# A change to a kernel

A Trainium2 kernel in Tile for eight cores. Each change is traced through the code before it is run; then its result is given, and at the end why.

## The inputs

From the reference program:

~~~python
D_MODEL = 1024
BATCH = 1
SEQ = 512
DEPTH = 2
N_MIXERS = 2
N_SSD = (DEPTH + 1) // 2
N_GMLP = DEPTH // 2
SSD_EXPAND = 2
SSD_INNER = SSD_EXPAND * D_MODEL
SSD_HEADDIM = 64
SSD_HEADS = SSD_INNER // SSD_HEADDIM
SSD_GROUPS = 8
SSD_STATE = 128
SSD_CONV_DIM = SSD_INNER + 2 * SSD_GROUPS * SSD_STATE
SSD_IN_DIM = 2 * SSD_INNER + 2 * SSD_GROUPS * SSD_STATE + SSD_HEADS
CONV_K = 4
CHUNK = 128
DT_MIN = 0.001
DT_MAX = 0.1
GMLP_INNER = 2 * D_MODEL
GMLP_GROUPS = 16
GMLP_GROUP_DIM = GMLP_INNER // GMLP_GROUPS
GMLP_CHUNK = 128
FFN_DIM = int(math.ceil((8 * D_MODEL / 3) / 256) * 256)
PLE_DIM = 256
RMS_EPS = 1e-6
LN_EPS = 1e-5
kernel_name = 'hybrid_ssd_gmlp_trunk'
_first_inputs = setup_float32
_narrow_inputs = setup_float32
~~~

The reference program's inputs, by name, type and shape, before any split over the cores:

~~~text
x: bfloat16 [1, 512, 1024]
p: bfloat16 [2, 1, 512, 256]
norm_mix: bfloat16 [2, 1024]
norm_ffn: bfloat16 [2, 1024]
ssd_w_in: bfloat16 [1, 1024, 6176]
ssd_conv_w: bfloat16 [1, 4, 4096]
ssd_conv_b: bfloat16 [1, 4096]
ssd_dt_bias: bfloat16 [1, 32]
ssd_a_log: bfloat16 [1, 32]
ssd_d: bfloat16 [1, 32]
ssd_norm_w: bfloat16 [1, 2048]
ssd_w_out: bfloat16 [1, 2048, 1024]
gmlp_w_in: bfloat16 [1, 1024, 4096]
gmlp_b_in: bfloat16 [1, 4096]
gmlp_ln_w: bfloat16 [1, 2048]
gmlp_ln_b: bfloat16 [1, 2048]
gmlp_w_s: bfloat16 [1, 16, 128, 128]
gmlp_b_s: bfloat16 [1, 16, 128]
gmlp_w_out: bfloat16 [1, 2048, 1024]
ffn_w_gate: bfloat16 [2, 1024, 2816]
ffn_w_up: bfloat16 [2, 1024, 2816]
ffn_w_down: bfloat16 [2, 2816, 1024]
ple_w_proj: bfloat16 [2, 256, 1024]
ple_norm: bfloat16 [2, 1024]
ple_gate_norm: bfloat16 [2, 1024]
ple_w_gate: bfloat16 [2, 1024, 1024]
final_norm: bfloat16 [1024]
~~~

## The kernel

This version passes the check below. Parts that the changes do not touch are left out, as marked.

~~~python
from concourse import mybir
import concourse.bass as bass
BF = mybir.dt.bfloat16
HF = mybir.dt.float16
F32 = mybir.dt.float32
ALU = mybir.AluOpType
ACT = mybir.ActivationFunctionType
# ... lines 8 to 14 stand in the diff
        "ssd_a_log": (None, W8),
        "ssd_d": (None, W8),
        "ssd_norm_w": (None, W8),
        "ssd_w_out": (None, W8, None),
        "gmlp_ln_w": (None, W8),
        "gmlp_ln_b": (None, W8),
        "gmlp_w_s": (None, W8, None, None),
        "gmlp_b_s": (None, W8, None),
        "gmlp_w_out": (None, W8, None),
        "ffn_w_gate": (None, None, W8),
        "ffn_w_up": (None, None, W8),
        "ffn_w_down": (None, W8, None),
    }
def kernel(tc, ins, outs):
# ... lines 29 to 35 stand in the diff
            earlier.ins.name,
            mybir.DependencyInfo(mybir.DependencyClass.Sync, mybir.DependencyReason.DATA),
            reason="issue order",
# ... lines 39 to 55 stand in the diff
            return pools[-1].tile(shape, dt, name=name)
        def et(shape, dt=BF, name=None):
            return ep.tile(shape, dt, name=name)
        def pt(shape, dt=F32, tag="a", name="pa"):
            return ps.tile(shape, dt, tag=tag, name=name, bufs={"a": 4, "t": 2, "s": 2}[tag])
        xr = et([128, 4, 1024], name="xr")
# ... lines 62 to 64 left out
        S.dma_start(out=vr0[:], in_=r2(ins["norm_mix"][0:1, :]))
        nc.sync.dma_start(out=xr[:, 0:2, :], in_=xin[:, 0:2, :])
        onesf = ct([128, 128], name="onesf")
# ... lines 68 to 70 left out
        ident = ct([128, 128], name="ident")
        P.affine_select(out=ident[:], in_=onesf[:], pattern=[[-1, 128]], compare_op=ALU.is_equal, fill=0.0, base=0, channel_multiplier=1)
        w_in = ins["ssd_w_in"][0]
        pid = nc.sync.partition_id()
# ... lines 75 to 87 left out
        P.dma_start(out=hv[:, 0, :], in_=ins["ssd_dt_bias"][0:1, :].to_broadcast((128, 4)))
        P.dma_start(out=hv[:, 1, :], in_=ins["ssd_a_log"][0:1, :].to_broadcast((128, 4)))
        vr1 = ct([22, 128], name="vr1")
# ... lines 91 to 93 left out
        P.dma_start(out=vr1[8:12, :], in_=cw[:, bass.ds(gpid * 128 + 2048, 128)])
        P.dma_start(out=vr1[12:16, :], in_=cw[:, bass.ds(gpid * 128 + 3072, 128)])
        P.dma_start(out=vr1[16:18, :], in_=r2(ins["ssd_conv_b"][:, bass.ds(gpid * 256, 256)]))
        P.dma_start(out=vr1[18:19, :], in_=ins["ssd_conv_b"][:, bass.ds(gpid * 128 + 2048, 128)])
        P.dma_start(out=vr1[19:20, :], in_=ins["ssd_conv_b"][:, bass.ds(gpid * 128 + 3072, 128)])
        P.dma_start(out=vr1[20:22, :], in_=r2(ins["ssd_norm_w"]))
        P.dma_start(out=hv[:, 2, :], in_=ins["ssd_d"][0:1, :].to_broadcast((128, 4)))
        tri = ct([128, 128], name="tri")
        P.affine_select(out=tri[:], in_=onesf[:], pattern=[[1, 128]], compare_op=ALU.is_ge, fill=0.0, base=0, channel_multiplier=-1)
        stri = ct([128, 128], name="stri")
        P.affine_select(out=stri[:], in_=onesf[:], pattern=[[-1, 128]], compare_op=ALU.is_gt, fill=0.0, base=0, channel_multiplier=1)
        mhalf = ct([128, 64], F32, name="mhalf")
        V.memset(mhalf[:], -0.5)
        def rsqrt(dst, src):
            p, n = src.shape
            P.tensor_tensor(dst, src, mhalf[0:p, 0:n], ALU.pow)
        xo = et([64, 1024], name="xo")
        po = et([64, 2, 256], name="po")
        vr2 = ct([68, 128], name="vr2")
        def late_rows():
            for j in range(4):
                P.dma_start(out=xo[16 * j : 16 * j + 16, :], in_=ins["x"][0][bass.ds(gpid * 16 + 128 * j, 16), :])
            P.dma_start(out=vr2[0:8, :], in_=r2(ins["norm_mix"][1:2, :]))
            P.dma_start(out=vr2[8:24, :], in_=r2(ins["norm_ffn"]))
            P.dma_start(out=vr2[24:40, :], in_=r2(ins["ple_norm"]))
            P.dma_start(out=vr2[40:56, :], in_=r2(ins["ple_gate_norm"]))
            P.dma_start(out=vr2[56:64, :], in_=ins["final_norm"][:].rearrange("(k c) -> k c", c=128))
            P.dma_start(out=vr2[64:66, :], in_=r2(ins["gmlp_b_in"][:, bass.ds(gpid * 256, 256)]))
            P.dma_start(out=vr2[66:68, :], in_=r2(ins["gmlp_ln_w"]))
            for j in range(4):
                P.dma_start(out=po[16 * j : 16 * j + 16, :, :], in_=ins["p"][:, 0, bass.ds(gpid * 16 + 128 * j, 16), :].rearrange("l t d -> t l d"))
        wo = et([128, 2, 1024], name="wo")
        nc.sync.dma_start(out=wo[:], in_=ins["ssd_w_out"][0].rearrange("(m p) c -> p m c", p=128))
        wg, wu, wd, wpg, wpp = [], [], [], [], []
        def load_ffn(l):
            g = ct([128, 8, 352], name=f"wg{l}")
            d1 = nc.sync.dma_start(out=g[:], in_=ins["ffn_w_gate"][l].rearrange("(k p) c -> p k c", p=128))
            u = ct([128, 8, 352], name=f"wu{l}")
            nc.sync.dma_start(out=u[:], in_=ins["ffn_w_up"][l].rearrange("(k p) c -> p k c", p=128))
            d = ct([128, 3, 1024], name=f"wd{l}")
            nc.sync.dma_start(out=d[:, 0:2, :], in_=ins["ffn_w_down"][l][0:256, :].rearrange("(k p) c -> p k c", p=128))
            nc.sync.dma_start(out=d[0:96, 2, :], in_=ins["ffn_w_down"][l][256:352, :])
            wg.append(g), wu.append(u), wd.append(d)
        def load_ple(l):
            pp = ct([128, 2, 1024], name=f"wpp{l}")
            nc.sync.dma_start(out=pp[:], in_=ins["ple_w_proj"][l].rearrange("(k p) c -> p k c", p=128))
            pg = ct([128, 8, 1024], name=f"wpg{l}")
# ... lines 141 to 152 stand in the diff
        nc.sync.dma_start(out=bvv[:], in_=ins["gmlp_b_in"][:, bass.ds(pid * 256 + 2048, 256)])
        bsr = ct([1, 2, 128], name="bsr")
# ... lines 155 to 177 stand in the diff
                sem = sems.pop(0)
                inc = cc.remote_dma_broadcast_einops(dst, src, remote_sem=sem, **kw)
                cc.wait_inc(sem, inc, acquire=[dst])
            pwm = pt([128, 256], F32, "s", "pss")
            for i in range(14):
                T.matmul(pwm[:], onesf[:], warm[:], start=True, stop=True)
# ... lines 184 to 187 left out
            vec1 = ct([128, 22], F32, name="vec1")
            vec = ct([128, 68], F32, name="vec")
            nmix = [nm0[:], vec[:, 0:8]]
            nffn = [vec[:, 8:16], vec[:, 16:24]]
            nple = [vec[:, 24:32], vec[:, 32:40]]
            nplg = [vec[:, 40:48], vec[:, 48:56]]
            nfin = vec[:, 56:64]
            def vecs(dst, src):
                n = dst.shape[1]
                pv = pt([128, n], BF, "t", "pt")
                T.transpose(pv[:], src[:], ident[0:n, 0:n])
                V.tensor_copy(dst[:], pv[:])
            identf = ct([128, 128], F32, name="identf")
# ... lines 201 to 203 left out
            hnT = et([128, 8, 512], HF, name="hnT")
            pre = et([128, 4, 515], HF, name="pre")
            V.memset(pre[:, :, 0:3], 0.0)
            rsb = et([128, 512], F32, name="rsb")
            ssx = ct([128, 4], F32, name="ssx")
            rsx = ct([128, 4], F32, name="rsx")
            def x_half(q):
                for j in (2 * q, 2 * q + 1):
                    sqx = wk.tile([128, 1024], BF, name="sqx")
                    if j % 2 == 0:
# ... lines 214 to 232 stand in the diff
                        if kk == 0:
# ... lines 234 to 246 stand in the diff
                        ident[:].rearrange("p (h c) -> p h c", c=64),
                        hv[:, 2, 2 * m : 2 * m + 2].unsqueeze(2).to_broadcast((128, 2, 64)),
                        ALU.mult,
                    )
            dt = ct([128, 4, 4], F32, name="dt")
            dab = ct([128, 4, 4], name="dab")
            sm = ct([128, 4, 12], F32, name="sm")
            Lm = et([128, 4, 512], name="Lm")
            bc4 = lambda a: a.unsqueeze(1).to_broadcast((128, 2, 4))
            def decay(q):
                sl = slice(2 * q, 2 * q + 2)
                pd = pt([128, 2, 4], F32, "s", "pss")
                for jj in range(2):
                    j = 2 * q + jj
                    for k in range(8):
                        T.matmul(pd[:, jj, :], hnT[:, k, 128 * j : 128 * j + 128], wdt[:, k, :], start=k == 0, stop=k == 7)
                v = wk.tile([128, 2, 4], F32, name="dtv")
                na = wk.tile([128, 2, 4], F32, name="dtn")
                V.tensor_tensor(v[:], pd[:], rsx[:, sl].unsqueeze(2).to_broadcast((128, 2, 4)), ALU.mult)
                V.tensor_tensor(v[:], v[:], bc4(hv[:, 0, :]), ALU.add)
                V.scalar_tensor_tensor(na[:], v[:], -1.0, v[:], ALU.mult, ALU.min)
                S.activation(na[:], na[:], ACT.Exp)
# ... lines 269 to 280 stand in the diff
                    V.tensor_tensor(
                        rh[:],
                        tri[:].unsqueeze(1).to_broadcast((128, 4, 128)),
# ... lines 284 to 292 stand in the diff
            h = ct([128, 8, 64], F32, name="h")
            pT = ct([128, 4, 64], name="pT")
            def own_rows():
                px = pt([128, 8, 64], BF, "t", "pt")
                for o in range(8):
                    T.transpose(px[:, o, :], xo[:, 128 * o : 128 * o + 128], ident[0:64, 0:64])
                V.tensor_copy(h[:], px[:])
                px = pt([128, 4, 64], BF, "t", "pt")
                for l in range(2):
                    for k in range(2):
                        T.transpose(px[:, 2 * l + k, :], po[:, l, 128 * k : 128 * k + 128], ident[0:64, 0:64])
                V.tensor_copy(pT[:], px[:])
            xbc = et([128, 4, 512], HF, name="xbc")
# ... lines 306 to 319 stand in the diff
                    pp = pt([128, N])
# ... lines 321 to 332 stand in the diff
                cs = slice(128 * j, 128 * j + 128)
                B, C = xbc[:, 2, cs], xbc[:, 3, cs]
                ptk = pt([128, 384], HF, "t", "pt")
                for c in range(3):
                    T.transpose(ptk[:, 128 * c : 128 * c + 128], xbc[:, c, cs], identh[:])
                pcb = pt([128, 128], F32, "s", "pss")
                T.matmul(pcb[:], B, C, start=True, stop=True)
                cbm = wk.tile([128, 128], BF, name="cbm")
                V.tensor_tensor(cbm[:], pcb[:], tri[:], ALU.mult)
                wm = wk.tile([128, 4, 128], BF, name="wm")
                V.tensor_tensor(wm[:], Lm[:, j, :].rearrange("p (h l) -> p h l", l=128), cbm[:].unsqueeze(1).to_broadcast((128, 4, 128)), ALU.mult)
                xd = wk.tile([128, 256], BF, name="xd")
                V.tensor_tensor(h4(xd[:]), h4(ptk[:, 0:256]), hb(dt[:, j, :]), ALU.mult)
                xe = wk.tile([128, 256], BF, name="xe")
# ... lines 347 to 352 stand in the diff
                    for hh in (2 * m, 2 * m + 1):
                        T.matmul(py[:, 64 * hh : 64 * hh + 64], wm[:, hh, :], xd[:, 64 * hh : 64 * hh + 64], start=False, stop=True, skip_group_check=True)
                if j > 0:
                    pyo = pt([128, 256])
                    T.matmul(pyo[:], C, st[:, j, :], start=True, stop=True)
                if j < 3:
                    pst = pt([128, 256])
                    T.matmul(pst[:], bt[:], xe[:], start=True, stop=True)
                    if j == 0:
                        V.tensor_copy(st[:, 1, :], pst[:])
                    else:
# ... lines 364 to 369 stand in the diff
                    V.tensor_tensor(h4(y1[:]), h4(pyo[:]), hb(sm[:, j, 0:4]), ALU.mult)
                    V.tensor_tensor(y1[:], y1[:], py[:], ALU.add)
                    V.tensor_tensor(g[:], y1[:], sz[:, j, :], ALU.mult)
                else:
                    V.tensor_tensor(g[:], py[:], sz[:, j, :], ALU.mult)
                gs = wk.tile([128, 256], BF, name="gs")
                ss = wk.tile([128, 1], F32, name="gss")
                S.activation(gs[:], g[:], ACT.Square, accum_out=ss[:])
                V.tensor_scalar(ss[:], ss[:], 1.0 / 256, 1e-5, ALU.mult, ALU.add)
# ... lines 379 to 417 stand in the diff
                    T.matmul(pn[:], sq[:, o, :], onesf[:, 0:1], start=o == 0, stop=o == 7)
                rs = wk.tile([nt, 1], F32, name="nrs")
# ... lines 420 to 461 stand in the diff
                for o in range(8):
                    for k in range(2):
# ... lines 464 to 504 stand in the diff
                rws = wk.tile([1, 2, 2, 128], BF, name="rws")
                rwf = wk.tile([1, 2, 128], F32, name="rwf")
# ... lines 507 to 512 stand in the diff
                    T.matmul(pc[:, g, :], lnbr[:, gs], rws[:, 0, g, :], start=True, stop=False)
# ... lines 514 to 586 stand in the diff
                    pf = pt([16, 512])
                    for o in range(4):
                        T.matmul(pf[:, 128 * o : 128 * o + 128], hw[:, 4 * i + o, :], identf[:], start=True, stop=True)
                    if i:
# ... lines 591 to 653 stand in the diff
~~~

## The check

Each version is built for the chip and then run in the instruction-level simulator with its race detector on. The run must end, and the outputs must be finite and agree with the reference within bounds. A version can fail by a data race, a semaphore race, a deadlock, NaN or inf, wrong values, a read of memory that it has not written, or a refusal by the build. The simulator fills memory that was never written with NaN and refuses most reads of bytes that still belong to an earlier tile. Tile gives a tile its slot at its first write; tiles of one tag take their slots in the order in which the code first writes them, while other ready work may be reordered; a deadlock over slots is found when the kernel is built.

## Change 1, to the kernel above

~~~diff
--- before.py
+++ after.py
@@ -8,7 +8,36 @@
 AX = mybir.AxisListType
 G = [list(range(8))]
 W8 = ("core_a", "core_b", "hbm")
-PARTS = [(0, 1), (1, 1), (2, 1), (3, 1)]
+NP = 4
+BUFS = {"esq": 1, "ew": 1, "rws": 1, "rwf": 1, "a2s": 3, "hns": 4, "nsq": 4, "nhw": 3, "nrs": 4, "hg": 3, "pth": 3, "pbase": 3, "sg": 3}
+SSD_TILES = ("sqx", "rh", "dtv", "dtn", "cbm", "wm", "xd", "xe", "bt", "sd", "g", "y1", "gs", "gss", "gn")
+class Steps:
+    def __init__(self):
+        self.now, self.live, self.done = 0.0, [], {}
+    def add(self, gen, prio):
+        self.live.append([gen, prio, self.now, None])
+    def fire(self, name, lat=0.0):
+        self.done[name] = self.now + lat
+    def run(self):
+        while self.live:
+            for th in self.live:
+                if th[3] is not None and th[3] in self.done:
+                    th[2], th[3] = max(th[2], self.done[th[3]]), None
+            free = [th for th in self.live if th[3] is None]
+            self.now = max(self.now, min(th[2] for th in free))
+            th = min((th for th in free if th[2] <= self.now), key=lambda th: (th[1], th[2]))
+            try:
+                r = next(th[0])
+            except StopIteration:
+                self.live.remove(th)
+                continue
+            if isinstance(r, str):
+                th[3] = r
+                continue
+            self.now += r[0]
+            th[2] = self.now + r[1]
+            if len(r) > 2:
+                th[1] = r[2]
 def input_shard_spec():
     return {
         "ssd_dt_bias": (None, W8),
@@ -29,7 +58,6 @@
     nc = tc.nc
     V, S, P, T = nc.vector, nc.scalar, nc.gpsimd, nc.tensor
     out = outs[0]
-    NP = len(PARTS)
     def dep(later, earlier):
         tc.add_manual_dep(
             later.ins,
@@ -39,17 +67,17 @@
         )
     with (
         tc.sbuf_pool(name="const", bufs=1) as cp,
-        tc.sbuf_pool(name="common", bufs=2) as common,
+        tc.sbuf_pool(name="common", bufs=3) as common,
         tc.psum_pool(name="ps", bufs=1) as ps,
     ):
         pools = [cp]
+        late_cm = []
         tmp_cm = tc.sbuf_pool(name="tmp0", bufs=2)
-        tmps = [tmp_cm.__enter__()]
+        tmp0 = tmp_cm.__enter__()
         class wk:
             @staticmethod
             def tile(shape, dt, name):
-                pool = common if name in ("a2s", "nsq", "nhw", "nrs", "hns") else tmps[-1]
-                return pool.tile(shape, dt, name=name)
+                return (tmp0 if name in SSD_TILES else common).tile(shape, dt, name=name, bufs=BUFS.get(name, 2))
         early_cm = tc.sbuf_pool(name="early", bufs=1)
         ep = early_cm.__enter__()
         def ct(shape, dt=BF, name=None):
@@ -141,12 +169,17 @@
             for q in range(2):
                 nc.sync.dma_start(out=pg[:, 4 * q : 4 * q + 4, :], in_=ins["ple_w_gate"][l].rearrange("(k p) c -> p k c", p=128)[:, 4 * q : 4 * q + 4, :])
             wpp.append(pp), wpg.append(pg)
+        def load_gmlp():
+            wgi = ct([128, 8, 512], name="wgi")
+            gin = ins["gmlp_w_in"][0]
+            nc.sync.dma_start(out=wgi[:, :, 256:512], in_=gin[:, bass.ds(pid * 256 + 2048, 256)].rearrange("(k p) c -> p k c", p=128))
+            nc.sync.dma_start(out=wgi[:, :, 0:256], in_=gin[:, bass.ds(pid * 256, 256)].rearrange("(k p) c -> p k c", p=128))
+            wgo = ct([128, 2, 1024], name="wgo")
+            nc.sync.dma_start(out=wgo[:], in_=ins["gmlp_w_out"][0].rearrange("(m p) c -> p m c", p=128))
+            return wgi, wgo
+        gw = []
         load_ffn(0)
         load_ple(0)
-        wgi = ct([128, 8, 512], name="wgi")
-        gin = ins["gmlp_w_in"][0]
-        nc.sync.dma_start(out=wgi[:, :, 256:512], in_=gin[:, bass.ds(pid * 256 + 2048, 256)].rearrange("(k p) c -> p k c", p=128))
-        nc.sync.dma_start(out=wgi[:, :, 0:256], in_=gin[:, bass.ds(pid * 256, 256)].rearrange("(k p) c -> p k c", p=128))
         wsn = ct([128, 2, 128], name="wsn")
         nc.sync.dma_start(out=wsn[:], in_=ins["gmlp_w_s"][0].rearrange("g t s -> t g s"))
         bvv = ct([1, 256], name="bvv")
@@ -155,23 +188,19 @@
         nc.sync.dma_start(out=bsr[:], in_=ins["gmlp_b_s"][:])
         lnbr = ct([1, 256], name="lnbr")
         nc.sync.dma_start(out=lnbr[:], in_=ins["gmlp_ln_b"][:])
-        wgo = ct([128, 2, 1024], name="wgo")
-        nc.sync.dma_start(out=wgo[:], in_=ins["gmlp_w_out"][0].rearrange("(m p) c -> p m c", p=128))
         a2a_d, ag_d, st_d, fin_d = {}, {}, {}, {}
         shared = []
-        fin = ct([64, 8, 1024], name="fin")
-        for q, (j0, nj) in enumerate(PARTS):
-            nt = 16 * nj
+        for q in range(NP):
             for s in range(4):
                 if s < 2:
-                    a2a_d[s, q] = ct([128, 8, 8 * nt], HF if s == 0 else BF, name=f"a2a{s}_{q}")
-                    ag_d[s, q] = ct([128, 8, 8, nt], HF, name=f"ag{s}_{q}")
+                    a2a_d[s, q] = ct([128, 8, 128], HF if s == 0 else BF, name=f"a2a{s}_{q}")
+                    ag_d[s, q] = ct([128, 8, 8, 16], HF, name=f"ag{s}_{q}")
                     shared += [a2a_d[s, q][:], ag_d[s, q][:]]
                 else:
                     a2a_d[s, q], ag_d[s, q] = a2a_d[1, q], ag_d[s - 2, q]
-            st_d[q] = ct([128, 8, nj, 6], F32, name=f"st{q}")
-            fin_d[q] = fin[16 * q : 16 * q + 16]
-            shared += [st_d[q][:], fin_d[q]]
+            st_d[q] = ct([128, 8, 6], F32, name=f"st{q}")
+            fin_d[q] = ag_d[0, q][:].rearrange("p r o t -> p (r o t)").bitcast(BF)
+            shared.append(st_d[q][:])
         with tc.collective(replica_groups=G, shared_outs=shared, sems=9 * NP) as cc:
             sems = list(cc.sems)
             def send(dst, src, **kw):
@@ -214,19 +243,14 @@
                         S.activation(sqx[:], xr[:, j, :], ACT.Square, accum_out=ssx[:, j : j + 1])
                     else:
                         V.scalar_tensor_tensor(sqx[:], xr[:, j, :], 1.0, xr[:, j, :], ALU.mult, ALU.mult, accum_out=ssx[:, j : j + 1])
-                sl = slice(2 * q, 2 * q + 2)
-                V.tensor_scalar(rsx[:, sl], ssx[:, sl], 1.0 / 1024, 1e-6, ALU.mult, ALU.add)
-                rsqrt(rsx[:, sl], rsx[:, sl])
-                pb = pt([128, 256], F32, "s", "pss")
-                for jj in range(2):
-                    T.matmul(pb[:, 128 * jj : 128 * jj + 128], rsx[:, 2 * q + jj : 2 * q + jj + 1].to_broadcast((128, 128)), identf[:], start=True, stop=True)
-                S.copy(rsb[:, 256 * q : 256 * q + 256], pb[:])
+                x_rs(q)
                 for k2 in range(4):
                     px = pt([128, 2, 256], BF, "t", "pt")
                     for kk in range(2):
                         k = 2 * k2 + kk
                         for jj in range(2):
                             T.transpose(px[:, kk, 128 * jj : 128 * jj + 128], xr[:, 2 * q + jj, 128 * k : 128 * k + 128], ident[:])
+                    yield 0.26, 0
                     for kk in range(2):
                         k = 2 * k2 + kk
                         dst = hnT[:, k, 256 * q : 256 * q + 256]
@@ -234,13 +258,26 @@
                             V.tensor_scalar(dst, px[:, kk, :], nmix[0][:, k : k + 1], None, ALU.mult)
                         else:
                             S.activation(dst, px[:, kk, :], ACT.Copy, scale=nmix[0][:, k : k + 1])
+            def x_rs(q):
+                sl = slice(2 * q, 2 * q + 2)
+                V.tensor_scalar(rsx[:, sl], ssx[:, sl], 1.0 / 1024, 1e-6, ALU.mult, ALU.add)
+                rsqrt(rsx[:, sl], rsx[:, sl])
+            def x_rsb(q):
+                pb = pt([128, 256], F32, "s", "pss")
+                for jj in range(2):
+                    T.matmul(pb[:, 128 * jj : 128 * jj + 128], rsx[:, 2 * q + jj : 2 * q + jj + 1].to_broadcast((128, 128)), identf[:], start=True, stop=True)
+                S.copy(rsb[:, 256 * q : 256 * q + 256], pb[:])
             dg = et([128, 4, 4, 128], HF, name="dg")
             dD = et([128, 2, 128], HF, name="dD")
             aneg = ct([128, 4], F32, name="aneg")
             def conv_setup():
                 for c in range(4):
-                    for t in range(4):
-                        P.tensor_scalar(dg[:, c, t, :], ident[:], vec1[:, 4 * c + t : 4 * c + t + 1], None, ALU.mult)
+                    (P if c % 2 else V).tensor_tensor(
+                        dg[:, c, :, :],
+                        ident[:].unsqueeze(1).to_broadcast((128, 4, 128)),
+                        vec1[:, 4 * c : 4 * c + 4].unsqueeze(2).to_broadcast((128, 4, 128)),
+                        ALU.mult,
+                    )
                 for m in range(2):
                     P.tensor_tensor(
                         dD[:, m, :].rearrange("p (h c) -> p h c", c=64),
@@ -269,12 +306,14 @@
                 S.activation(na[:], na[:], ACT.Ln, bias=1.0)
                 V.scalar_tensor_tensor(dt[:, sl, :], v[:], 0.0, na[:], ALU.max, ALU.add)
                 V.tensor_tensor(dab[:, sl, :], dt[:, sl, :], bc4(aneg[:]), ALU.mult)
+                yield 0.6, 3.2
                 pm = pt([128, 2, 12], F32, "s", "pss")
                 for jj in range(2):
                     j = 2 * q + jj
                     for i, mt in enumerate((tri, stri, onesf)):
                         T.matmul(pm[:, jj, 4 * i : 4 * i + 4], mt[:], dab[:, j, :], start=True, stop=True)
                 S.activation(sm[:, sl, :], pm[:], ACT.Exp)
+                rhs = []
                 for jj in range(2):
                     j = 2 * q + jj
                     rh = wk.tile([128, 4, 128], BF, name="rh")
@@ -284,9 +323,14 @@
                         dab[:, j, :].unsqueeze(2).to_broadcast((128, 4, 128)),
                         ALU.mult,
                     )
+                    rhs.append(rh)
+                yield 0.15, 0.9
+                for jj in range(2):
                     pl = pt([128, 512])
-                    T.matmul(pl[:], stri[:], rh[:], start=True, stop=True)
-                    S.activation(Lm[:, j, :], pl[:], ACT.Exp)
+                    T.matmul(pl[:], stri[:], rhs[jj][:], start=True, stop=True)
+                    S.activation(Lm[:, 2 * q + jj, :], pl[:], ACT.Exp)
+                    yield 0.27, 0.3
+                E.fire(f"decay{q}", 0.6)
             def aneg_setup():
                 S.activation(aneg[:], hv[:, 1, :], ACT.Exp)
                 V.tensor_scalar(aneg[:], aneg[:], -1.0, None, ALU.mult)
@@ -306,14 +350,17 @@
             sz = et([128, 4, 256], F32, name="sz")
             yT = et([128, 2, 512], HF, name="yT")
             st = et([128, 5, 256], name="st")
-            def in_xbc(q):
+            def in_xbc(q, cs):
                 t0, N = 256 * q, 256
-                for c in range(4):
+                for c in cs:
                     w = (wx[:, :, 0:128], wx[:, :, 128:256], wb[:], wc[:])[c]
                     pp = pt([128, N])
                     for k in range(8):
                         T.matmul(pp[:], w[:, k, :], hnT[:, k, t0 : t0 + N], start=k == 0, stop=k == 7)
+                    if c == 0:
+                        x_rsb(q)
                     V.tensor_tensor(pre[:, c, 3 + t0 : 3 + t0 + N], pp[:], rsb[:, t0 : t0 + N], ALU.mult)
+                    yield 1.05, 0
             def conv(q):
                 t0, N = 256 * q, 256
                 for c in range(4):
@@ -321,12 +368,14 @@
                     for t in range(4):
                         T.matmul(pp[:], dg[:, c, t, :], pre[:, c, t0 + t : t0 + t + N], start=t == 0, stop=t == 3)
                     S.activation(xbc[:, c, t0 : t0 + N], pp[:], ACT.Silu, bias=vec1[:, 16 + c : 17 + c])
+                    yield 0.53, 0
             def in_z(q):
                 for j in (2 * q, 2 * q + 1):
                     pp = pt([128, 256])
                     for k in range(8):
                         T.matmul(pp[:], hnT[:, k, 128 * j : 128 * j + 128], wz[:, k, :], start=k == 0, stop=k == 7)
                     S.activation(sz[:, j, :], pp[:], ACT.Silu, scale=rsx[:, j : j + 1])
+                    yield 1.05, 0
             hb = lambda a: a.unsqueeze(2).to_broadcast((128, 4, 64))
             h4 = lambda a: a.rearrange("p (h c) -> p h c", c=64)
             def ssd_chunk(j):
@@ -347,6 +396,9 @@
                 P.tensor_tensor(h4(xe[:]), h4(xd[:]), hb(sm[:, j, 4:8]), ALU.mult)
                 bt = wk.tile([128, 128], BF, name="bt")
                 S.copy(bt[:], ptk[:, 256:384])
+                yield 0.35, 1.7
+                if j > 0:
+                    yield f"st{j}"
                 py = pt([128, 256])
                 for m in range(2):
                     T.matmul(py[:, 128 * m : 128 * m + 128], xbc[:, m, cs], dD[:, m, :], start=True, stop=False, skip_group_check=True)
@@ -364,6 +416,7 @@
                         sd = wk.tile([128, 256], F32, name="sd")
                         P.tensor_tensor(h4(sd[:]), h4(st[:, j, :]), hb(sm[:, j, 8:12]), ALU.mult)
                         V.tensor_tensor(st[:, j + 1, :], sd[:], pst[:], ALU.add)
+                    E.fire(f"st{j + 1}", 1.2)
                 g = wk.tile([128, 256], F32, name="g")
                 if j > 0:
                     y1 = wk.tile([128, 256], F32, name="y1")
@@ -379,39 +432,43 @@
                 rsqrt(ss[:], ss[:])
                 gn = wk.tile([128, 256], HF, name="gn")
                 V.tensor_scalar(gn[:], g[:], ss[:], None, ALU.mult)
+                yield 0.65, 3.4
                 pg = pt([128, 2, 128], HF, "t", "pt")
                 for m in range(2):
                     T.transpose(pg[:, m, :], gn[:, 128 * m : 128 * m + 128], identh[:])
                 for m in range(2):
                     V.tensor_scalar(yT[:, m, cs], pg[:, m, :], vec1[:, 20 + m : 21 + m], None, ALU.mult)
+                yield 0.13, 0.7
             def partial_send(s, q, rows, movs):
-                j0, nj = PARTS[q]
-                nt, N = 16 * nj, 128 * nj
-                src = wk.tile([128, 8, 8, nt], HF if s == 0 else BF, "a2s")
-                per = 512 // N
-                for o2 in range(8 // per):
-                    pp = pt([128, per, N])
-                    for oo in range(per):
-                        o = per * o2 + oo
+                src = wk.tile([128, 8, 8, 16], HF if s == 0 else BF, "a2s")
+                for o2 in range(2):
+                    pp = pt([128, 4, 128])
+                    for oo in range(4):
+                        o = 4 * o2 + oo
                         for i, (w, mv) in enumerate(zip(rows, movs)):
                             T.matmul(pp[:, oo, :], w[:, 128 * o : 128 * o + 128], mv, start=i == 0, stop=i == len(movs) - 1)
-                    dst = src[:, :, per * o2 : per * o2 + per, :].rearrange("p s o t -> p o s t")
-                    sv = pp[:].rearrange("p o (s t) -> p o s t", t=nt)
+                    dst = src[:, :, 4 * o2 : 4 * o2 + 4, :].rearrange("p s o t -> p o s t")
+                    sv = pp[:].rearrange("p o (s t) -> p o s t", t=16)
                     if o2 % 2:
                         S.copy(dst, sv)
                     else:
                         V.tensor_copy(dst, sv)
+                    if o2 == 0:
+                        yield 0.265 * len(movs), 0
                 send(a2a_d[s, q][:], src[:].rearrange("p s o t -> p s (o t)"), rearrange="R p S f -> S p R f")
+                yield 0.265 * len(movs), 3.6, q / 10
             def rows_of(q):
-                j0, nj = PARTS[q]
-                return h[:, :, 16 * j0 : 16 * (j0 + nj)]
+                return h[:, :, 16 * q : 16 * q + 16]
             def reduce_rows(s, q):
-                nt = 16 * PARTS[q][1]
-                pp = pt([128, 8, nt])
+                pp = pt([128, 8, 16])
                 for r in range(8):
                     T.matmul(pp[:].rearrange("p o t -> p (o t)"), ident[:], a2a_d[s, q][:, r, :], start=r == 0, stop=r == 7)
                 hr = rows_of(q)
                 V.tensor_tensor(hr, hr, pp[:], ALU.add)
+            def square_rows(q):
+                sq = wk.tile([128, 8, 16], BF, name="nsq")
+                S.activation(sq[:], rows_of(q), ACT.Square)
+                return sq
             def token_rs(sq, nt):
                 pn = pt([nt, 1], F32, "s", "pss")
                 for o in range(8):
@@ -420,42 +477,39 @@
                 V.tensor_scalar(rs[:], pn[:], 1.0 / 1024, 1e-6, ALU.mult, ALU.add)
                 rsqrt(rs[:], rs[:])
                 return rs
-            def token_rstd(sq, nt):
-                rs = token_rs(sq, nt)
+            def spread(rs, nt):
                 pb = pt([128, nt], F32, "s", "pss")
                 T.matmul(pb[:], rs[:].to_broadcast((nt, 128)), identf[0:nt, 0:nt], start=True, stop=True)
                 return pb
-            def norm_rows(q, w, name):
-                nt = 16 * PARTS[q][1]
+            def norm_send(s, q, w):
                 hr = rows_of(q)
-                sq = wk.tile([128, 8, nt], BF, name="nsq")
-                S.activation(sq[:], hr, ACT.Square)
-                hw = wk.tile([128, 8, nt], F32, name="nhw")
-                P.tensor_tensor(hw[:], hr, w.unsqueeze(2).to_broadcast((128, 8, nt)), ALU.mult)
-                rs = token_rstd(sq, nt)
-                hn = wk.tile([128, 8, nt], HF, name=name)
-                V.tensor_tensor(hn[:], hw[:], rs[:].unsqueeze(1).to_broadcast((128, 8, nt)), ALU.mult)
-                return hn
-            def norm_send(s, q, w):
-                hn = norm_rows(q, w, "hns")
-                d = ag_d[s, q]
-                send(d[:].rearrange("p r o t -> p r (o t)"), hn[:].rearrange("p o t -> p (o t)"), repeat="R p f -> S p R f")
+                sq = square_rows(q)
+                hw = wk.tile([128, 8, 16], F32, name="nhw")
+                P.tensor_tensor(hw[:], hr, w.unsqueeze(2).to_broadcast((128, 8, 16)), ALU.mult)
+                yield 0.1, 1.0
+                rs = token_rs(sq, 16)
+                yield 0.25, 1.2
+                pb = spread(rs, 16)
+                hn = wk.tile([128, 8, 16], HF, name="hns")
+                V.tensor_tensor(hn[:], hw[:], pb[:].unsqueeze(1).to_broadcast((128, 8, 16)), ALU.mult)
+                send(ag_d[s, q][:].rearrange("p r o t -> p r (o t)"), hn[:].rearrange("p o t -> p (o t)"), repeat="R p f -> S p R f")
+                yield 0.1, 2.6, 2 + s + q / 10
             def ffn(l, s_in, s_out, q):
-                nt, N = 16 * PARTS[q][1], 128 * PARTS[q][1]
                 d = ag_d[s_in, q]
-                mid = wk.tile([128, 3, N], BF, name="mid")
+                mid = wk.tile([128, 3, 128], BF, name="mid")
                 for t in range(3):
                     M = 128 if t < 2 else 96
-                    pgu = pt([128, 2, N])
+                    pgu = pt([128, 2, 128])
                     for i, w in enumerate((wg[l], wu[l])):
                         for k in range(8):
                             T.matmul(pgu[:M, i, :], w[:, k, 128 * t : 128 * t + M], d[:, :, k, :], start=k == 0, stop=k == 7)
-                    sg = wk.tile([128, N], F32, name="sg")
+                    sg = wk.tile([128, 128], F32, name="sg")
                     S.activation(sg[:M, :], pgu[:M, 0, :], ACT.Silu)
                     V.tensor_tensor(mid[:M, t, :], sg[:M, :], pgu[:M, 1, :], ALU.mult)
+                    yield 1.05, 0.9 if t == 2 else 0
                 rows = [wd[l][:, 0, :], wd[l][:, 1, :], wd[l][0:96, 2, :]]
                 movs = [mid[:, 0, :], mid[:, 1, :], mid[0:96, 2, :]]
-                partial_send(s_out, q, rows, movs)
+                yield from partial_send(s_out, q, rows, movs)
             eh = ct([128, 2, 8, 64], F32, name="eh")
             def ple_embed(l):
                 pe = pt([128, 8, 64])
@@ -464,41 +518,44 @@
                         T.matmul(pe[:, o, :], wpp[l][:, k, 128 * o : 128 * o + 128], pT[:, 2 * l + k, :], start=k == 0, stop=k == 1)
                 sq = wk.tile([128, 8, 64], BF, name="esq")
                 S.activation(sq[:], pe[:], ACT.Square)
-                rs = token_rstd(sq, 64)
                 ew = wk.tile([128, 8, 64], F32, name="ew")
                 V.scalar_tensor_tensor(ew[:], pe[:], 0.5, nple[l].unsqueeze(2).to_broadcast((128, 8, 64)), ALU.mult, ALU.mult)
-                V.tensor_tensor(eh[:, l, :, :], ew[:], rs[:].unsqueeze(1).to_broadcast((128, 8, 64)), ALU.mult)
+                yield 0.55, 1.0
+                rs = token_rs(sq, 64)
+                yield 0.25, 1.2
+                pb = spread(rs, 64)
+                V.tensor_tensor(eh[:, l, :, :], ew[:], pb[:].unsqueeze(1).to_broadcast((128, 8, 64)), ALU.mult)
+                yield 0.1, 0
             def ple(l, q):
-                j0, nj = PARTS[q]
-                nt = 16 * nj
                 hr = rows_of(q)
-                hg = wk.tile([128, 8, nt], HF, name="hg")
-                V.scalar_tensor_tensor(hg[:], hr, 1.0 / 16, nplg[l].unsqueeze(2).to_broadcast((128, 8, nt)), ALU.mult, ALU.mult)
-                sq = wk.tile([128, 8, nt], BF, name="nsq")
-                S.activation(sq[:], hr, ACT.Square)
-                e = eh[:, l, :, 16 * j0 : 16 * (j0 + nj)]
-                base = wk.tile([128, 8, nt], F32, name="pbase")
-                pp = pt([128, 8, nt])
+                hg = wk.tile([128, 8, 16], HF, name="hg")
+                V.scalar_tensor_tensor(hg[:], hr, 1.0 / 16, nplg[l].unsqueeze(2).to_broadcast((128, 8, 16)), ALU.mult, ALU.mult)
+                sq = square_rows(q)
+                e = eh[:, l, :, 16 * q : 16 * q + 16]
+                base = wk.tile([128, 8, 16], F32, name="pbase")
+                P.tensor_tensor(base[:], hr, e, ALU.add)
+                yield 0.53, 1.1
+                rs = token_rs(sq, 16)
+                pp = pt([128, 8, 16])
                 for o in range(8):
                     for k in range(8):
                         T.matmul(pp[:, o, :], wpg[l][:, k, 128 * o : 128 * o + 128], hg[:, k, :], start=k == 0, stop=k == 7)
-                rs = token_rstd(sq, nt)
-                rb = wk.tile([128, nt], F32, name="prb")
-                S.copy(rb[:], rs[:])
-                P.tensor_tensor(base[:], hr, e, ALU.add)
-                th = wk.tile([128, 8, nt], F32, name="pth")
-                V.tensor_tensor(th[:], pp[:], rb[:].unsqueeze(1).to_broadcast((128, 8, nt)), ALU.mult)
+                pb = spread(rs, 16)
+                rb = wk.tile([128, 16], F32, name="prb")
+                S.copy(rb[:], pb[:])
+                th = wk.tile([128, 8, 16], F32, name="pth")
+                V.tensor_tensor(th[:], pp[:], rb[:].unsqueeze(1).to_broadcast((128, 8, 16)), ALU.mult)
                 S.activation(th[:], th[:], ACT.Tanh, scale=8.0)
                 V.tensor_tensor(th[:], th[:], e, ALU.mult)
                 V.tensor_tensor(hr, base[:], th[:], ALU.add)
             wsT = ct([128, 2, 128], name="wsT")
             Cg = ct([128, 2, 128], F32, name="Cg")
-            epsc = ct([128, 1], F32, name="epsc")
             def gmlp_setup():
                 pw = pt([128, 2, 128], BF, "t", "pt")
                 for g in range(2):
                     T.transpose(pw[:, g, :], wsn[:, g, :], ident[:])
                 V.tensor_tensor(wsT[:], pw[:], tri[:].unsqueeze(1).to_broadcast((128, 2, 128)), ALU.mult)
+                yield 0.15, 0.8
                 prs = pt([128, 2, 128], F32, "s", "pss")
                 for g in range(2):
                     T.matmul(prs[0:1, g, :], onesf[:, 0:1], wsT[:, g, :], start=True, stop=True)
@@ -507,6 +564,7 @@
                 V.tensor_copy(rwf[:], prs[0:1, :, :])
                 V.tensor_copy(rws[:, 0, :, :], rwf[:])
                 V.tensor_tensor(rws[:, 1, :, :], rwf[:], rws[:, 0, :, :], ALU.subtract)
+                yield 0.15, 1.2
                 pc = pt([128, 2, 128], F32, "s", "pss")
                 for g in range(2):
                     gs = slice(128 * g, 128 * g + 128)
@@ -514,73 +572,56 @@
                     T.matmul(pc[:, g, :], lnbr[:, gs], rws[:, 1, g, :], start=False, stop=False)
                     T.matmul(pc[:, g, :], onesf[0:1, :], bsr[:, g, :], start=False, stop=True)
                 V.tensor_copy(Cg[:], pc[:])
-            vvs, uus = {}, {}
-            def gmlp_v(q):
-                j0, nj = PARTS[q]
+                yield 0.4, 0
+            def gmlp(q):
                 d = ag_d[1, q]
-                vv = wk.tile([128, nj, 256], F32, name="vv")
-                bst = wk.tile([128, nj, 6], F32, name="bst")
-                for jj in range(nj):
-                    dc = wk.tile([128, 8, 128], HF, name="dc")
-                    V.tensor_copy(
-                        dc[:].rearrange("p k (r i) -> p k r i", i=16),
-                        d[:, :, :, 16 * jj : 16 * jj + 16].rearrange("p r k i -> p k r i"),
-                    )
-                    pp = pt([128, 256])
+                wgi, wgo = gw
+                dc = wk.tile([128, 8, 128], HF, name="dc")
+                V.tensor_copy(dc[:].rearrange("p k (r i) -> p k r i", i=16), d[:].rearrange("p r k i -> p k r i"))
+                uu = wk.tile([128, 2, 128], BF, name="uu")
+                def u_part(g):
+                    pu = pt([128, 128])
                     for k in range(8):
-                        T.matmul(pp[:], dc[:, k, :], wgi[:, k, 256:512], start=k == 0, stop=False)
-                    T.matmul(pp[:], onesf[0:1, :], bvv[:], start=False, stop=True)
-                    S.activation(vv[:, jj, :], pp[:], ACT.Gelu)
-                    V.bn_stats(bst[:, jj, :], vv[:, jj, :])
-                send(st_d[q][:].rearrange("p r j s -> p r (j s)"), bst[:].rearrange("p j s -> p (j s)"), repeat="R p f -> S p R f")
-                vvs[q] = vv
-            def gmlp_u(q):
-                j0, nj = PARTS[q]
-                N = 128 * nj
-                d = ag_d[1, q]
-                uu = wk.tile([128, 2, N], BF, name="uu")
-                pu = pt([128, 2, N])
+                        T.matmul(pu[:], wgi[:, k, 128 * g : 128 * g + 128], d[:, :, k, :], start=k == 0, stop=k == 7)
+                    S.activation(uu[:, g, :], pu[:], ACT.Gelu, bias=vec[:, 64 + g : 65 + g])
+                u_part(0)
+                yield 0.53, 0.3
+                vv = wk.tile([128, 256], F32, name="vv")
+                bst = wk.tile([128, 6], F32, name="bst")
+                pp = pt([128, 256])
+                for k in range(8):
+                    T.matmul(pp[:], dc[:, k, :], wgi[:, k, 256:512], start=k == 0, stop=False)
+                T.matmul(pp[:], onesf[0:1, :], bvv[:], start=False, stop=True)
+                S.activation(vv[:], pp[:], ACT.Gelu)
+                V.bn_stats(bst[:], vv[:])
+                send(st_d[q][:], bst[:], repeat="R p f -> S p R f")
+                yield 1.2, 0
+                u_part(1)
+                yield 0.53, 2.9, q / 10
+                mv = wk.tile([128, 2], F32, name="mv")
+                rs = wk.tile([128, 1], F32, name="lrs")
+                V.bn_aggr(mv[:], st_d[q][:].rearrange("p r s -> p (r s)"))
+                V.tensor_scalar(rs[:], mv[:, 1:2], 1e-5, None, ALU.add)
+                rsqrt(rs[:], rs[:])
+                vn = wk.tile([128, 256], BF, name="vn")
+                V.tensor_scalar(vn[:], vv[:], mv[:, 0:1], rs[:], ALU.subtract, ALU.mult)
+                yield 0, 1.9
+                pm = pt([128, 2, 128])
                 for g in range(2):
-                    for k in range(8):
-                        T.matmul(pu[:, g, :], wgi[:, k, 128 * g : 128 * g + 128], d[:, :, k, :], start=k == 0, stop=k == 7)
-                    S.activation(
-                        uu[:, g, :].rearrange("p (j r i) -> p r j i", j=nj, i=16),
-                        pu[:, g, :].rearrange("p (r j i) -> p r j i", j=nj, i=16),
-                        ACT.Gelu,
-                        bias=vec[:, 64 + g : 65 + g],
-                    )
-                uus[q] = uu
-            def gmlp_mix(q):
-                j0, nj = PARTS[q]
-                N = 128 * nj
-                vv, uu = vvs[q], uus[q]
-                mv = wk.tile([128, nj, 2], F32, name="mv")
-                rs = wk.tile([128, nj], F32, name="lrs")
-                vn = wk.tile([128, nj, 256], BF, name="vn")
-                agg = wk.tile([128, nj, 8, 6], F32, name="agg")
-                V.tensor_copy(agg[:], st_d[q][:].rearrange("p r j s -> p j r s"))
-                for jj in range(nj):
-                    V.bn_aggr(mv[:, jj, :], agg[:, jj, :, :].rearrange("p r s -> p (r s)"))
-                V.tensor_scalar(rs[:], mv[:, :, 1], 1e-5, None, ALU.add)
-                rsqrt(rs[:], rs[:])
-                for jj in range(nj):
-                    V.tensor_scalar(vn[:, jj, :], vv[:, jj, :], mv[:, jj, 0:1], rs[:, jj : jj + 1], ALU.subtract, ALU.mult)
-                gm = wk.tile([128, 2, N], BF, name="gm")
+                    T.matmul(pm[:, g, :], vn[:, 128 * g : 128 * g + 128], wsT[:, g, :], start=True, stop=True)
+                gm = wk.tile([128, 2, 128], BF, name="gm")
+                m1 = wk.tile([128, 2, 128], F32, name="m1")
                 for g in range(2):
-                    pm = pt([128, nj, 128])
-                    for jj in range(nj):
-                        T.matmul(pm[:, jj, :], vn[:, jj, 128 * g : 128 * g + 128], wsT[:, g, :], start=True, stop=True)
-                    m1 = wk.tile([128, nj, 128], F32, name="m1")
-                    V.scalar_tensor_tensor(m1[:], pm[:], vec[:, 66 + g : 67 + g], Cg[:, g, :].unsqueeze(1).to_broadcast((128, nj, 128)), ALU.mult, ALU.add)
-                    V.tensor_tensor(gm[:, g, :], m1[:].rearrange("p j t -> p (j t)"), uu[:, g, :], ALU.mult)
-                movs = [gm[:, g, :].rearrange("p (j r i) -> p r j i", j=nj, i=16) for g in range(2)]
-                partial_send(2, q, [wgo[:, g, :] for g in range(2)], movs)
+                    V.scalar_tensor_tensor(m1[:, g, :], pm[:, g, :], vec[:, 66 + g : 67 + g], Cg[:, g, :], ALU.mult, ALU.add)
+                V.tensor_tensor(gm[:], m1[:], uu[:], ALU.mult)
+                yield 0.14, 1.2
+                yield from partial_send(2, q, [wgo[:, g, :] for g in range(2)], [gm[:, g, :] for g in range(2)])
             def final_rows(q):
                 hr = rows_of(q)
                 hw = wk.tile([128, 8, 16], F32, name="nhw")
                 P.tensor_tensor(hw[:], hr, nfin.unsqueeze(2).to_broadcast((128, 8, 16)), ALU.mult)
-                sq = wk.tile([128, 8, 16], BF, name="nsq")
-                S.activation(sq[:], hr, ACT.Square)
+                sq = square_rows(q)
+                yield 0.1, 1.0
                 rs = token_rs(sq, 16)
                 ot = wk.tile([16, 1024], BF, name="ot")
                 for i in range(2):
@@ -591,63 +632,84 @@
                         S.activation(ot[:, 512:1024], pf[:], ACT.Copy, scale=rs[:])
                     else:
                         V.tensor_scalar(ot[:, 0:512], pf[:], rs[:], None, ALU.mult)
-                send(fin_d[q], ot[:], repeat="R p f -> S p R f")
-                nc.sync.dma_start(out=out[0, 128 * q : 128 * q + 128, :].rearrange("(r i) d -> i r d", i=16), in_=fin_d[q])
-            def out_proj(q):
-                j0, nj = PARTS[q]
-                movs = [yT[:, m, 128 * j0 : 128 * (j0 + nj)].rearrange("p (j r i) -> p r j i", j=nj, i=16) for m in range(2)]
-                partial_send(0, q, [wo[:, m, :] for m in range(2)], movs)
-            x_half(0)
-            aneg_setup()
-            decay(0)
-            in_xbc(0)
-            x_half(1)
-            decay(1)
-            vecs(vec1, vr1)
-            conv_setup()
-            conv(0)
-            in_z(0)
-            in_xbc(1)
-            late_rows()
-            for j in range(2):
-                ssd_chunk(j)
-                out_proj(j)
-            conv(1)
-            in_z(1)
-            for j in range(2, 4):
-                ssd_chunk(j)
-                out_proj(j)
-            vecs(vec, vr2)
-            own_rows()
-            early_cm.__exit__(None, None, None)
-            tmp_cm.__exit__(None, None, None)
-            tmp_cm = tc.sbuf_pool(name="tmp1", bufs=2, reuse_waits="tile")
-            tmps.append(tmp_cm.__enter__())
-            late_cm = tc.sbuf_pool(name="late", bufs=1, reuse_waits="tile")
-            pools.append(late_cm.__enter__())
-            load_ffn(1)
-            load_ple(1)
+                send(fin_d[q], ot[:], repeat="R p f -> S (R p) f")
+                nc.sync.dma_start(out=out[0, 128 * q : 128 * q + 128, :], in_=fin_d[q])
+                yield 2.3, 0
+            E = Steps()
+            def front():
+                yield from x_half(0)
+                E.fire("x0", 0.4)
+                yield from in_xbc(0, (0, 1))
+                yield from x_half(1)
+                E.fire("x1", 0.4)
+                vecs(vec1, vr1)
+                conv_setup()
+                yield from in_xbc(0, (2, 3))
+                yield from conv(0)
+                E.fire("conv0", 0.4)
+                late_rows()
+                yield from in_z(0)
+                yield from in_xbc(1, (0, 1, 2, 3))
+                yield from conv(1)
+                E.fire("conv1", 0.4)
+                yield from in_z(1)
+                vecs(vec, vr2)
+                own_rows()
+                E.fire("own", 0.4)
+                yield 0.6, 0
+            def decay_thread(q):
+                yield f"x{q}"
+                if q == 0:
+                    aneg_setup()
+                yield from decay(q)
+            left = [0, 1, 2, 3]
+            def part(q):
+                yield f"conv{q // 2}"
+                yield f"decay{q // 2}"
+                yield from ssd_chunk(q)
+                yield from partial_send(0, q, [wo[:, m, :] for m in range(2)], [yT[:, m, 128 * q : 128 * q + 128] for m in range(2)])
+                left.remove(q)
+                if not left:
+                    switch()
+                yield "own"
+                reduce_rows(0, q)
+                yield from norm_send(0, q, nffn[0])
+                yield "late"
+                yield from ffn(0, 0, 1, q)
+                yield "embed0"
+                reduce_rows(1, q)
+                yield from ple(0, q)
+                yield 1.9, 3.0
+                yield from norm_send(1, q, nmix[1])
+                yield from gmlp(q)
+                reduce_rows(2, q)
+                yield from norm_send(2, q, nffn[1])
+                yield from ffn(1, 2, 3, q)
+                reduce_rows(3, q)
+                yield from ple(1, q)
+                yield 1.9, 3.0
+                yield from final_rows(q)
+            def switch():
+                early_cm.__exit__(None, None, None)
+                tmp_cm.__exit__(None, None, None)
+                late_cm.append(tc.sbuf_pool(name="late", bufs=1, reuse_waits="tile"))
+                pools.append(late_cm[0].__enter__())
+                gw.extend(load_gmlp())
+                load_ffn(1)
+                load_ple(1)
+                E.fire("late")
+            def embed_thread():
+                yield "late"
+                yield from ple_embed(0)
+                E.fire("embed0")
+                yield from gmlp_setup()
+                yield 0, 15
+                yield from ple_embed(1)
+            E.add(front(), 8)
+            for q in range(2):
+                E.add(decay_thread(q), -1)
             for q in range(NP):
-                reduce_rows(0, q)
-                norm_send(0, q, nffn[0])
-            ple_embed(0)
-            gmlp_setup()
-            for q in range(NP):
-                ffn(0, 0, 1, q)
-                reduce_rows(1, q)
-                ple(0, q)
-                norm_send(1, q, nmix[1])
-            ple_embed(1)
-            for q in range(NP):
-                gmlp_v(q)
-                gmlp_u(q)
-                gmlp_mix(q)
-                reduce_rows(2, q)
-                norm_send(2, q, nffn[1])
-            for q in range(NP):
-                ffn(1, 2, 3, q)
-                reduce_rows(3, q)
-                ple(1, q)
-                final_rows(q)
-            late_cm.__exit__(None, None, None)
-            tmp_cm.__exit__(None, None, None)
+                E.add(part(q), 1 + q / 10)
+            E.add(embed_thread(), 0.9)
+            E.run()
+            late_cm[0].__exit__(None, None, None)
~~~

### Trace

1. Hunks in order.
 - `PARTS` goes; `NP = 4`, `BUFS`, `SSD_TILES` and the build-time scheduler `Steps` arrive.
 - `common` holds every tag outside `SSD_TILES`, and `tmp1` is gone.
 - `wgi`/`wgo` move into `load_gmlp()`, called after the switch.
 - `fin` (16 KiB) is dropped; `fin_d[q]` becomes a BF bitcast of `ag_d[0, q]`.
 - `x_half` is split into `x_rs`/`x_rsb`, and `conv_setup` uses wide `tensor_tensor`.
 - `decay`, `in_*`, `conv`, `ssd_chunk`, `partial_send`, `norm_send`, `ffn`, `ple*`, `gmlp*` and `final_rows` become generators.
 - The final send is `"R p f -> S (R p) f"`, and the driver is threads under `E.run()`.

2. Shapes of the alias. `ag_d[0, q]` is [128, 8, 8, 16] HF, so 1024 × 2 = 2048 bytes per partition; as BF that is [128, 1024]. `ot` is [16, 1024], and rank R fills partitions 16R to 16R+15. The store `out[0, 128 * q : 128 * q + 128, :]` puts row 16R+i at token 128q+16R+i, matching `xo`, loaded from `gpid * 16 + 128 * j`.

3. Can a peer's final send overwrite `ag_d[0, q]` while this core still reads it as `ag_d[2, q]`? Its last readers are the `ffn(1, 2, 3, q)` matmuls. They feed `mid`, `mid` feeds all of `pp`, and `pp` feeds `src`, which is sent for s=3. A peer's `final_rows(q)` follows `reduce_rows(3, q)`, which reads all eight slices of `a2a_d[3, q]` after `cc.wait_inc`. So the peer's send follows this core's reads through data. `ag_d[0]` reused for s=2 is covered likewise by the s=1 exchange.

4. `a2a_d[1, q]` serves s=1, 2, 3. A peer's s=2 send needs `st_d` from this core, which needs its `norm_send(1, q)`, after `reduce_rows(1, q)`. An s=3 send needs `ag_d[2, q]` from this core, after `reduce_rows(2, q)`. Both overwrites are ordered.

5. Semaphores per q: four a2a, three ag, one st, one fin = 9; `sems=9 * NP` is 36. The schedule is built from constants, so every core pops in the same order.

6. Is a buffer read before its write in issue order? `sz[:, j]` is the doubtful one, as `conv0` fires before `in_z(0)`. Let T be that firing. `in_z` j=0 is issued at T and time becomes T+1.05. Parts 0 and 1 take first halves to T+1.75, due again at T+3.1 and T+3.45. The front issues j=1 at T+1.75. Part 0's second half, which reads `sz[:, 0, :]`, comes at T+3.1 or later. The same count holds for j=2, 3 after `conv1`; part 0 then waits on `own`, and part 1 is in the delay after its send.

7. `rsb`: `x_rsb(q)` runs under `c == 0`, before its first multiply; `(2, 3)` comes after `(0, 1)` for q=0. `dg`: `conv_setup` precedes `conv(0)`, and `vec1[:, 4c:4c+4]` gives the old index 4c+t. `vec`, `h`, `pT`: written before `own` fires; parts yield on it, and the embed thread, which reads `pT`, yields on `late`. `own_rows` is issued near T'+2.8 (T' is `conv1`), while part 2's second half starts at T'+3.1, so `switch()` comes later and `xo`/`po` are not read after `early` closes.

8. `eh[:, 1]` has no event of its own. After `late`, the embed thread needs about 6 us, the 15 us pause and 3 us: some 25 us, at priority 0.9. Part 0 reaches `ple(1, 0)` after ffn 9, ple 6.5, norm 5, gmlp with send 13, norm 5 and ffn 9: about 48 us. `wsT` and `Cg` finish near 7 us against gmlp's 21. The margins are wide.

9. Can `Steps.run` take `min` of an empty list? The front stays free until `own`; parts 2 and 3 remain until the last sender calls `switch()`, which fires `late`. Part 3 waiting on `st3` leaves part 2 free; for `embed0` the embed thread is free. A free thread always exists.

10. Slots. PSUM tiles are consumed before a yield, except `px` in `x_half`; no part uses tag "t" then. `rh` (2): decay(0) consumes its pair about 5.5 us after `x0`, while decay(1) writes near 7.9. `wm`, `xd`, `bt` (2): parts 0 and 1 finish before `conv1`. `nsq`, `nhw` (4) allow one per part.

11. `uu` and `vv` have two slots; could three gmlp parts be open? `uu` lives about 7.5 us. Parts are spaced by an ffn (4.75 us of TensorE) plus ple (2.4 us), so two are normally live. If a third entered, its first write waits while part 0's later ready work may move ahead: part 0's `pm` needs one of four "a" slots, with at most three held by part 2's two `pu` and part 3's `pu` (its `pp` drains once `vn` frees `vv`). `mid`, `hg` and `a2s` have similar spacing. No cycle is found, though exact schedule times remain estimates.

12. Space before the switch, in bytes.
 - `common`: `a2s` 6144, norms 4224, `mid`/`sg` 3072, embed 3072, ple 3968, setup 2048, gmlp 11456, `ot` 4096 = 38080.
 - Const: weights 37888, exchange buffers 33536, rest about 14400 = 85824.
 - `tmp0`: 19648.
 - Printed early tiles: 51232; the projection weights have unprinted declarations, about 12352 by their slices.
 - Sum: about 207136 against about 208 KiB, leaving roughly 5.7 KiB.

 Relative to the passing version, `common` gains about 31.9 KB and const loses 28.7 KB. After the switch, late is 50176, so the total falls. It fits, with the unprinted tiles the uncertainty.

13. Legality. `conv_setup` on GpSimd reads only SBUF; the Trainium skill's PSUM page bars that engine from PSUM. `hn`, `eh` and `th` each take one PSUM input (`rb` is copied to SBUF first), keeping that page's one-PSUM-tensor rule for VectorE. `bn_aggr` reads [128, 48] contiguous, so the `agg` copy is unneeded with one chunk. The `(R p)` send targets SBUF partitions as a DMA; the Trainium skill does not say what the einops helper accepts.

14. Forecast: a pass. The riskiest new access is the final send into `ag_d[0, q]`, closed by `reduce_rows(3, q)` reading every core's slice first. Remaining doubt lies in slot lifetimes under interleaving and in the tight space.

Verdict before the run: it passes the check (chance of passing: 73 in 100).

### Result

The version passed the check.

## Why change 1 passed

A near version read memory that it had not written, or went out of bounds:

~~~text
concourse.bass_interp.WorkerFailure: Worker process crashed during simulation: 1 (exit code 1), 2 (exit code 1), 3 (exit code 1), 4 (exit code 1), 5 (exit code 1), 6 (exit code 1), 7 (exit code 1), 8 (exit code 1)
Worker 1 raised RuntimeError: Attempt to read data for sbuf tensor rsb_229 (id: 61) accessed memory that's uninitialized
(The other workers' errors are in this exception's `raised`, and on stderr.)
~~~

From that version to this one:

~~~diff
--- before.py
+++ after.py
@@ -244,4 +244,5 @@
                     else:
                         V.scalar_tensor_tensor(sqx[:], xr[:, j, :], 1.0, xr[:, j, :], ALU.mult, ALU.mult, accum_out=ssx[:, j : j + 1])
+                x_rs(q)
                 for k2 in range(4):
                     px = pt([128, 2, 256], BF, "t", "pt")
@@ -262,4 +263,5 @@
                 V.tensor_scalar(rsx[:, sl], ssx[:, sl], 1.0 / 1024, 1e-6, ALU.mult, ALU.add)
                 rsqrt(rsx[:, sl], rsx[:, sl])
+            def x_rsb(q):
                 pb = pt([128, 256], F32, "s", "pss")
                 for jj in range(2):
@@ -296,5 +298,4 @@
                     for k in range(8):
                         T.matmul(pd[:, jj, :], hnT[:, k, 128 * j : 128 * j + 128], wdt[:, k, :], start=k == 0, stop=k == 7)
-                x_rs(q)
                 v = wk.tile([128, 2, 4], F32, name="dtv")
                 na = wk.tile([128, 2, 4], F32, name="dtn")
@@ -357,4 +358,6 @@
                     for k in range(8):
                         T.matmul(pp[:], w[:, k, :], hnT[:, k, t0 : t0 + N], start=k == 0, stop=k == 7)
+                    if c == 0:
+                        x_rsb(q)
                     V.tensor_tensor(pre[:, c, 3 + t0 : 3 + t0 + N], pp[:], rsb[:, t0 : t0 + N], ALU.mult)
                     yield 1.05, 0
~~~

The easiest place to break is `rsb` under generator issue order. `E.fire("x0", 0.4)` only records that `decay_thread(0)` may resume 0.4 later. `front` does not yield there: in the same `next` it enters `in_xbc(0, (0, 1))` and issues the multiply that reads `rsb[:, t0 : t0 + N]`. Priority -1 cannot put decay's first instructions ahead of that read.

In the near version `x_rs(q)` also held the `rsb` copy and was called from `decay`, so the read was issued before any write of `rsb`. The message "rsb_229 ... accessed memory that's uninitialized" fits exactly that. It does not name the instruction, but the multiply in `in_xbc` is the only printed reader of `rsb`, and it is first issued at c=0 of `in_xbc(0, ...)`.

This version ties the write to the reader's own thread. `if c == 0: x_rsb(q)` stands just before the multiply, for q=0 in `(0, 1)` and for q=1 in `(0, 1, 2, 3)`; c=2 and 3 of q=0 come later. `x_rs(q)` in `x_half` has written `rsx` by then, which also serves `decay` and `in_z`.

The rule comes from the code and the message: the order in which instructions are issued fixes which write a read depends on, and a fired event binds only threads that yield on its name.

On a chip. No chip run of this version is shown, and a pass in the simulator leaves that open.

The trace in hindsight. The forecast was right. Step 7 decided it, naming `x_rsb(q)` under `c == 0`, though without asking what the 0.4 delay would do.

Step 10, "decay(0) consumes its pair about 5.5 us after `x0`, while decay(1) writes near 7.9": by the yields the pair is written near 5.39, consumed at 6.59 and 7.39, and decay(1) writes at 8.72. Step 10, "`nsq`, `nhw` (4)": `nhw` has 3. Step 12, "norms 4224": with three `nhw` slots 3712, so `common` is 37568, its gain about 31.4 KB and the sum 206624, which leaves about 6.2 KiB. Step 6's count after `conv0` left out decay(1), which takes two turns of 0.27 there: by the yields the first halves run to T+2.29, parts 0 and 1 are due again at T+3.37 and T+3.99, and the front issues j=1 at T+2.29. The order it claims still holds, and its count is right after `conv1`. Step 7, "part 2's second half starts at T'+3.1": it is due then, but starts at T'+3.5, behind the front's last turn and part 0; `switch()` still comes later.

Step 11's slot argument was an estimate; step 12 rested on left-out declarations and step 13 on the unprinted einops helper. The pass settles that the build accepted these here. No second fault was named.

To carry over. When straight-line kernel code becomes cooperative threads, check for each buffer shared across threads that its first write is issued before the first read: an event with a delay does not order a reader that never yields on it.
